# Weight-side block sums of the seven-product down projection moved from the vector engine to GpSimd, with the vector split and the GpSimd work list reordered to match

A Trainium2 kernel in raw Bass, reviewed for correctness before it was run.

## The reference

~~~python
import math
import jax, jax.numpy as jnp
from jax import lax
import numpy as np
D_MODEL = 2048
BATCH = 1
SEQ = 256
DEPTH = 2
CHUNK = 64
HEAD_DIM = 64
ROPE_THETA = 10000.0
EPS = 1e-6
NEG_INF = -1e30
A_HEADS = 8
A_BACK = 8
REL_CLIP = 128
A_WIDTH = A_HEADS * HEAD_DIM
B_HEADS = 16
B_KV_HEADS = 2
B_GROUP = B_HEADS // B_KV_HEADS
WINDOW = 128
B_BACK = WINDOW // CHUNK - 1
B_WIDTH = B_HEADS * HEAD_DIM
B_KV_WIDTH = B_KV_HEADS * HEAD_DIM
C_HEADS = 4
C_DIM = HEAD_DIM
C_VDIM = 2 * HEAD_DIM
C_WIDTH = C_HEADS * C_VDIM
Q_BLOCK = 128
MIX_WIDTH = A_WIDTH + B_WIDTH + C_WIDTH
IN_COLS = [A_WIDTH, A_WIDTH, A_WIDTH, B_WIDTH, B_KV_WIDTH, B_KV_WIDTH, C_WIDTH, C_WIDTH, C_WIDTH]
IN_WIDTH = sum(IN_COLS)
D_FF = 4 * D_MODEL
kernel_name = "hybrid_chunk_streaming_encoder"
def rmsnorm(x, g):
    xf = x.astype(jnp.float32)
    y = xf * lax.rsqrt(jnp.mean(xf * xf, axis=-1, keepdims=True) + EPS)
    return (y * g.astype(jnp.float32)).astype(x.dtype)
def rope_tables(seq, dtype):
    inv_freq = 1.0 / (ROPE_THETA ** (jnp.arange(0, HEAD_DIM, 2, dtype=jnp.float32) / HEAD_DIM))
    ang = jnp.arange(seq, dtype=jnp.float32)[:, None] * inv_freq[None, :]
    ang = jnp.concatenate([ang, ang], axis=-1)
    return jnp.cos(ang).astype(dtype), jnp.sin(ang).astype(dtype)
def apply_rope(x, cos, sin):
    shape = (1, x.shape[1]) + (1,) * (x.ndim - 3) + (x.shape[-1],)
    c, s = cos.reshape(shape), sin.reshape(shape)
    half = x.shape[-1] // 2
    rot = jnp.concatenate([-x[..., half:], x[..., :half]], axis=-1)
    return x * c + rot * s
def chunk_band(t, n_back):
    b, s, h, d = t.shape
    nc = s // CHUNK
    tc = t.reshape(b, nc, CHUNK, h, d)
    pad = jnp.pad(tc, ((0, 0), (n_back, 0), (0, 0), (0, 0), (0, 0)))
    return jnp.concatenate([pad[:, j:j + nc] for j in range(n_back + 1)], axis=2)
def band_valid(nc, n_back):
    c = jnp.arange(nc)[:, None]
    j = jnp.arange(n_back + 1)[None, :]
    return jnp.repeat((c - n_back + j) >= 0, CHUNK, axis=1)
def mixer_chunked_relbias(q, k, v, q_g, k_g, rel_bias):
    b, s, h, d = q.shape
    nc = s // CHUNK
    q = rmsnorm(q, q_g)
    k = rmsnorm(k, k_g)
    qc = q.reshape(b, nc, CHUNK, h, d)
    kb = chunk_band(k, A_BACK)
    vb = chunk_band(v, A_BACK)
    scores = jnp.einsum('bnqhd,bnkhd->bnhqk', qc, kb).astype(jnp.float32) * (d ** -0.5)
    band_len = (A_BACK + 1) * CHUNK
    rel = (A_BACK * CHUNK + jnp.arange(CHUNK))[:, None] - jnp.arange(band_len)[None, :]
    idx = jnp.clip(rel, -REL_CLIP, REL_CLIP) + REL_CLIP
    scores = scores + rel_bias.astype(jnp.float32)[:, idx][None, None]
    valid = band_valid(nc, A_BACK)
    scores = jnp.where(valid[None, :, None, None, :], scores, NEG_INF)
    p = jax.nn.softmax(scores, axis=-1)
    out = jnp.einsum('bnhqk,bnkhd->bnqhd', p.astype(v.dtype), vb)
    return out.reshape(b, s, h * d)
def mixer_swa_sinks(q, k, v, q_g, k_g, sinks, cos, sin):
    b, s, h, d = q.shape
    nc = s // CHUNK
    q = apply_rope(rmsnorm(q, q_g), cos, sin)
    k = apply_rope(rmsnorm(k, k_g), cos, sin)
    qc = q.reshape(b, nc, CHUNK, B_KV_HEADS, B_GROUP, d)
    kb = chunk_band(k, B_BACK)
    vb = chunk_band(v, B_BACK)
    scores = jnp.einsum('bnqhgd,bnjhd->bnhgqj', qc, kb).astype(jnp.float32) * (d ** -0.5)
    valid = band_valid(nc, B_BACK)
    scores = jnp.where(valid[None, :, None, None, None, :], scores, NEG_INF)
    sink = jnp.broadcast_to(
        sinks.astype(jnp.float32).reshape(1, 1, B_KV_HEADS, B_GROUP, 1, 1),
        scores.shape[:-1] + (1,))
    p = jax.nn.softmax(jnp.concatenate([scores, sink], axis=-1), axis=-1)[..., :-1]
    out = jnp.einsum('bnhgqj,bnjhd->bnqhgd', p.astype(v.dtype), vb)
    return out.reshape(b, s, h * d)
def mixer_diff(q, k, v, q_g, k_g, lq1, lk1, lq2, lk2, subln_g, lam_init, cos, sin):
    b, s = q.shape[0], q.shape[1]
    q = apply_rope(rmsnorm(q, q_g), cos, sin)
    k = apply_rope(rmsnorm(k, k_g), cos, sin)
    lam = (jnp.exp(jnp.sum(lq1.astype(jnp.float32) * lk1.astype(jnp.float32)))
           - jnp.exp(jnp.sum(lq2.astype(jnp.float32) * lk2.astype(jnp.float32))) + lam_init)
    outs = []
    for i in range(s // Q_BLOCK):
        kend = (i + 1) * Q_BLOCK
        qi = q[:, i * Q_BLOCK:kend]
        ki = k[:, :kend]
        vi = v[:, :kend]
        scores = jnp.einsum('bqhpd,bkhpd->bhpqk', qi, ki).astype(jnp.float32) * (C_DIM ** -0.5)
        q_chunk = (i * Q_BLOCK + jnp.arange(Q_BLOCK)) // CHUNK
        k_chunk = jnp.arange(kend) // CHUNK
        allowed = k_chunk[None, :] <= q_chunk[:, None]
        scores = jnp.where(allowed[None, None, None], scores, NEG_INF)
        p = jax.nn.softmax(scores, axis=-1)
        diff = p[:, :, 0] - lam * p[:, :, 1]
        outs.append(jnp.einsum('bhqk,bkhd->bqhd', diff.astype(v.dtype), vi))
    out = jnp.concatenate(outs, axis=1)
    out = rmsnorm(out, subln_g) * (1.0 - lam_init)
    return out.reshape(b, s, C_WIDTH)
def setup_inputs(seed: int = 0) -> dict:
    key = jax.random.key(seed)
    ks = jax.random.split(key, 20)
    f32 = jnp.float32
    def nrm(k, shape, scale):
        return jax.random.normal(k, shape, f32) * scale
    def gain(k, shape):
        return 1.0 + 0.02 * jax.random.normal(k, shape, f32)
    L = DEPTH
    return {
        "x": jax.random.normal(ks[0], (BATCH, SEQ, D_MODEL), f32),
        "norm1_g": gain(ks[1], (L, D_MODEL)),
        "w_in": nrm(ks[2], (L, D_MODEL, IN_WIDTH), D_MODEL ** -0.5),
        "a_qnorm_g": gain(ks[3], (L, HEAD_DIM)),
        "a_knorm_g": gain(ks[4], (L, HEAD_DIM)),
        "a_rel_bias": nrm(ks[5], (L, A_HEADS, 2 * REL_CLIP + 1), 0.1),
        "b_qnorm_g": gain(ks[6], (L, HEAD_DIM)),
        "b_knorm_g": gain(ks[7], (L, HEAD_DIM)),
        "b_sinks": nrm(ks[8], (L, B_HEADS), 0.5),
        "c_qnorm_g": gain(ks[9], (L, C_DIM)),
        "c_knorm_g": gain(ks[10], (L, C_DIM)),
        "c_lambda_q1": nrm(ks[11], (L, C_DIM), 0.1),
        "c_lambda_k1": nrm(ks[12], (L, C_DIM), 0.1),
        "c_lambda_q2": nrm(ks[13], (L, C_DIM), 0.1),
        "c_lambda_k2": nrm(ks[14], (L, C_DIM), 0.1),
        "c_subln_g": gain(ks[15], (L, C_VDIM)),
        "w_out": nrm(ks[16], (L, MIX_WIDTH, D_MODEL), MIX_WIDTH ** -0.5),
        "norm2_g": gain(ks[17], (L, D_MODEL)),
        "w_up": nrm(ks[18], (L, D_MODEL, D_FF), D_MODEL ** -0.5),
        "w_down": nrm(ks[19], (L, D_FF, D_MODEL), D_FF ** -0.5),
    }
def reference(x, norm1_g, w_in, a_qnorm_g, a_knorm_g, a_rel_bias, b_qnorm_g, b_knorm_g, b_sinks,
              c_qnorm_g, c_knorm_g, c_lambda_q1, c_lambda_k1, c_lambda_q2, c_lambda_k2, c_subln_g,
              w_out, norm2_g, w_up, w_down):
    b, s, _ = x.shape
    cos, sin = rope_tables(s, x.dtype)
    splits = np.cumsum(IN_COLS)[:-1].tolist()
    for l in range(DEPTH):
        h = rmsnorm(x, norm1_g[l])
        proj = h @ w_in[l]
        aq, ak, av, bq, bk, bv, cq, ck, cv = jnp.split(proj, splits, axis=-1)
        out_a = mixer_chunked_relbias(
            aq.reshape(b, s, A_HEADS, HEAD_DIM), ak.reshape(b, s, A_HEADS, HEAD_DIM),
            av.reshape(b, s, A_HEADS, HEAD_DIM), a_qnorm_g[l], a_knorm_g[l], a_rel_bias[l])
        out_b = mixer_swa_sinks(
            bq.reshape(b, s, B_HEADS, HEAD_DIM), bk.reshape(b, s, B_KV_HEADS, HEAD_DIM),
            bv.reshape(b, s, B_KV_HEADS, HEAD_DIM), b_qnorm_g[l], b_knorm_g[l], b_sinks[l], cos, sin)
        lam_init = 0.8 - 0.6 * math.exp(-0.3 * l)
        out_c = mixer_diff(
            cq.reshape(b, s, C_HEADS, 2, C_DIM), ck.reshape(b, s, C_HEADS, 2, C_DIM),
            cv.reshape(b, s, C_HEADS, C_VDIM), c_qnorm_g[l], c_knorm_g[l],
            c_lambda_q1[l], c_lambda_k1[l], c_lambda_q2[l], c_lambda_k2[l], c_subln_g[l],
            lam_init, cos, sin)
        mixed = jnp.concatenate([out_a, out_b, out_c], axis=-1)
        x = x + mixed @ w_out[l]
        h2 = rmsnorm(x, norm2_g[l])
        x = x + jnp.square(jax.nn.relu(h2 @ w_up[l])) @ w_down[l]
    return x
_drawn_inputs = setup_inputs
def setup_inputs(seed=0):
    import zlib
    import numpy as np
    out = dict(_drawn_inputs(seed))
    spreads = {}
    factors = {'norm1_g': 3.223,
     'a_qnorm_g': 8.0,
     'a_knorm_g': 8.0,
     'a_rel_bias': 6.883,
     'b_qnorm_g': 8.0,
     'b_knorm_g': 8.0,
     'b_sinks': 8.0,
     'c_qnorm_g': 5.85,
     'c_knorm_g': 5.398,
     'c_lambda_q1': 4.092,
     'c_lambda_q2': 3.028,
     'c_lambda_k2': 2.67,
     'c_subln_g': 6.217}
    for name, (base, spread) in spreads.items():
        noise = np.random.default_rng([zlib.crc32(name.encode()), seed]).standard_normal(out[name].shape)
        drawn = base * np.exp(spread * noise) if base else spread * noise
        out[name] = __import__('jax').numpy.asarray(drawn.astype(out[name].dtype))
    for name, factor in factors.items():
        out[name] = (out[name] * factor).astype(out[name].dtype)
    return out
~~~

## The kernel before

This version passed the check below.

Parts that the change does not touch are left out, as marked.

~~~python
from contextlib import ExitStack
import concourse.bass as bass
import numpy as np
from concourse import mybir
F32 = mybir.dt.float32
F32R = mybir.dt.float32r
I32 = mybir.dt.int32
ALU = mybir.AluOpType
ACT = mybir.ActivationFunctionType
AX_X = mybir.AxisListType.X
P = 128
D = 2048
SEQ = 256
DEPTH = 2
CHUNK = 64
HD = 64
EPS = 1e-6
MASKED = -8e30
RT = SEQ // P
KT = D // P
IN_W = 4352
D_FF = 4 * D
CW = 512
REL = 128
RB = 2 * REL + 1
EXT = 384
PROJ = [("Cq", 2816, 512), ("Ck", 3328, 512), ("Cv", 3840, 512), ("Bkv", 2560, 256), ("Bq0", 1536, 512),
        ("Bq1", 2048, 512), ("Aq", 0, 512), ("Ak", 512, 512), ("Av", 1024, 512)]
NPROJ = len(PROJ)
UPC = 8
QK = [0, 1, 3, 4, 5, 6, 7]
ROPED = [0, 1, 3, 4, 5]
PU = NPROJ * UPC
PAIRS_CB, PAIRS_A = [6, 7, 2, 3, 4, 5], [0, 1]
OUT = ([(c, k) for c in (0, 1) for k in PAIRS_CB] + [(c, k) for k in PAIRS_A for c in (0, 1)]
       + [(c, k) for c in (2, 3) for k in PAIRS_CB + PAIRS_A])
OUT_LAST = {c: PU + max(i for i, u in enumerate(OUT) if u[0] == c) for c in range(4)}
UP0 = PU + len(OUT)
LOOP0 = UP0 + 32
LOOPS, LOOP_UNITS = 3, 64
DOWN3 = LOOP0 + LOOPS * LOOP_UNITS
UNITS = DOWN3 + 32
AHEAD = 4
RAWS = 8
FIRST_LOADS = 4
CHUNKS = NPROJ + 4 + 4 + 4 * LOOPS + 2
EVICTIONS = [(CHUNKS - 1) // 2, CHUNKS // 2]
LOOP_EVICTIONS = 2
PAIR_UNITS = 32
KPS = 8
SEVEN = (1, 3, 5, 7)
BLOCKS = {b: [kp % 4 for kp in SEVEN if kp // 4 == b] for b in range(2)}
SEVENS = (LOOPS * 2 + 1) * len(SEVEN)
TURN_OUTS = 9
LAYER_OUTS = LOOPS * TURN_OUTS + 4
TAIL = DOWN3 + 2 * KPS
TURNS = LOOPS + 1
SUMMED_UNITS = list(range(55, 83, 2))
SUMMED_PAIR = [LOOP0 + LOOP_UNITS * i + 16 * d + m for i in range(LOOPS) for d in range(2) for m in (0, 8)]
SUMMED_PAIR += [DOWN3, DOWN3 + 8]
SUMMED_UNITS += SUMMED_PAIR
NEGATED_AHEAD = 6
VECTOR_SPLITS = UNITS - len(SUMMED_UNITS)
POOL_SCALES = {61: 6, 69: 7}
JOBS = 32
PAIRS = JOBS // 2
PAIR_AT = {**{25 + 4 * h: h for h in range(4)}, **{49 + 2 * n: 4 + n for n in range(8)}, **{71 + 2 * n: 12 + n for n in range(4)}}
EXPS = {s + 1: n for s, n in PAIR_AT.items()}
SCORES_AT = {s - (7 <= n <= 12 or n == 15): n for s, n in PAIR_AT.items()}
COMBINE = {s + 3: n for s, n in PAIR_AT.items() if n < 4}
WEIGHT = {s + (1 if n == 4 else 2): n for s, n in PAIR_AT.items() if n >= 4}
EXPS_FIRST = [s for s, n in EXPS.items() if n == 4]
FILLS = 28
PROBS_T = {**{s + 5: n for s, n in PAIR_AT.items() if n < 4},
           **{s + 3 + m: 2 * n - 4 + m for s, n in PAIR_AT.items() if n >= 4 for m in range(2)}}
VALUES = {s + (7 if n < 4 else 7 if n == 11 else 5): n for s, n in PAIR_AT.items()}
MIXES = len(VALUES)
POST_C = {46: 0, 50: 1}
T_USE = {**{n + 3: ("x1", 5 + n) for n in range(3)}, 14: ("qk", 0, 0), 15: ("qk", 0, 1), 23: ("qk", 1, 0), 24: ("qk", 1, 1),
         39: ("qk", 3, 0), 46: ("qk", 4, 0), 47: ("qk", 4, 1), 53: ("qk", 5, 0), 55: ("qk", 5, 1), 57: ("mixC", 6),
         59: ("qk", 6, 0), 61: ("qk", 6, 1), 65: ("mixC", 7), 67: ("qk", 7, 0), 69: ("qk", 7, 1)}
for _c in range(4):
    for _n in range(2):
        T_USE[OUT_LAST[_c] + 2 + 2 * _n + (3 if _c == 1 else 0)] = ("x2", 2 * _c + _n)
for _n in range(4):
    T_USE[DOWN3 + 21 + 2 * _n] = ("x1", _n)
T_USE[DOWN3 + 29] = ("x1", 4)
T_STEPS = sorted(T_USE)
T_NUMBER = {s: n for n, s in enumerate(T_STEPS)}
T_USES = len(T_STEPS)
T_BEFORE = 6
PANEL_STEPS = [s for s in T_STEPS if T_USE[s][0] != "qk"]
PANEL_NUMBER = {s: n for n, s in enumerate(PANEL_STEPS)}
PANELS = len(PANEL_STEPS)
PANELS_BEFORE = 5
PANEL_OF_MIX = {T_USE[s][1]: n for n, s in enumerate(PANEL_STEPS) if T_USE[s][0] == "mixC"}
FIRST_X2 = min(n for n, s in enumerate(PANEL_STEPS) if T_USE[s][0] == "x2")
NORM_AT = {11: (0, 1), 13: (0, 0), 20: (1, 1), 22: (1, 0), 38: (3, 0), 45: (4, 0), 46: (4, 1), 52: (5, 0), 54: (5, 1),
           58: (6, 0), 60: (6, 1), 66: (7, 0), 68: (7, 1)}
NORMS = list(NORM_AT.values())
ROPES = [(0, 0), (1, 0), (3, 0), (3, 1), (4, 0), (4, 1), (5, 0), (5, 1)]
STATS_AT = {8 * c + 7 + 1: c for c in QK}
STATS_EARLY = (56, 64)
EARLY_PANELS = [s for s in PANEL_STEPS if s < UPC]
FIRST_HI = {**{s: [s + 3] for s in range(6)}, 6: [9, 10], 7: [11]}
FIRST_SPLITS = {**{s: [s + 2] for s in range(6)}, 6: [8, 9], 7: [10, 11]}
# ... lines 107 to 110 left out
C_ID, C_MASK, C_MASKB, C_COS, C_SIN, CONSTS = 0, 128, 384, 640, 704, 768
# ... lines 112 to 115 left out
CONST_COS = P
CONST_SIN, CONST_MASK, CONST_MASKB = CONST_COS + 64, CONST_COS + 128, CONST_COS + 132
ON_CHIP = CONST_MASKB + 4
BIG = 3.0e38
# ... lines 120 to 126 left out
def encoder(nc, x_in, norm1_g, w_in, a_qnorm_g, a_knorm_g, a_rel_bias, b_qnorm_g, b_knorm_g, b_sinks, c_qnorm_g,
            c_knorm_g, c_lambda_q1, c_lambda_k1, c_lambda_q2, c_lambda_k2, c_subln_g, w_out, norm2_g, w_up, w_down,
            consts, out):
    with ExitStack() as ctx:
        def sb(name, shape, dt=F32):
            return ctx.enter_context(nc.sbuf_tensor(name, shape, dt))
        def sem(name):
            return ctx.enter_context(nc.semaphore(name))
# ... lines 135 to 144 left out
        with ExitStack() as mlp_only:
            def over(name, shape, dt=F32):
                return mlp_only.enter_context(nc.sbuf_tensor(name, shape, dt))
# ... lines 148 to 165 left out
        with ExitStack() as mlp_only:
            row_scale = mlp_only.enter_context(nc.sbuf_tensor("row_scale", [P, SEQ], F32))
        gains = sb("gains", [P, DEPTH, 4, HD])
        with ExitStack() as mlp_only:
            s_raw = mlp_only.enter_context(nc.sbuf_tensor("s_raw", [P, 2, 4, P], F32))
# ... lines 171 to 184 left out
        psum = ctx.enter_context(nc.psum_tensor("psum", [P, 8, CW], F32))
# ... lines 186 to 188 left out
        ext_dram = nc.dram_tensor("ext_bias", (DEPTH, 8, EXT), F32, kind="Internal").ap()
# ... lines 190 to 254 left out
        H_CHUNKS = 16
        class Place:
            def __init__(self, l, i=None):
                self.l, self.i = l, i
            def at(self, per_layer, n, per_turn=0):
                v = self.l * per_layer + n
                return v if self.i is None else v + self.i * per_turn
            def unit(self, u):
                return self.at(UNITS, u, LOOP_UNITS)
            def evictions(self, chunk):
# ... lines 265 to 326 left out
        def pair_at(pl, u):
# ... lines 328 to 330 left out
            return None
        def seven_at(pl, u):
            at = pair_at(pl, u)
            if at is None or at[2] // 2 not in SEVEN:
# ... lines 335 to 337 left out
        def sevens_after(pl, d):
            return pl.l * SEVENS + (2 * pl.i + d + 1) * len(SEVEN)
        def k_blocks(kp):
            return 8 * (kp // 4) + kp % 4, 8 * (kp // 4) + kp % 4 + 4
        def sums_made(pl, s, part, c, k, lag):
# ... lines 343 to 354 left out
        def load_x(eng, k):
            cols = slice(k * 2 * P, (k + 1) * 2 * P)
            eng.dma_start(x[:, :, cols], x_in[0, :, cols].rearrange("(r p) n -> p r n", p=P)).then_inc(x_loaded[k], 16)
        block = ctx.enter_context(nc.Block())
        @block.sync
        def _(sp):
            def raw_is_free(pl, u):
                if is_summed(pl, u - RAWS):
                    sp.wait_ge(*lo_sum_of(pl, u - RAWS))
                    if has_own_lo(pl, u - RAWS):
                        sp.wait_ge(hi_ready, pl.unit(u - RAWS + 1))
                else:
                    sp.wait_ge(split_done, vector_splits(pl.unit(u - RAWS + 1)) + RAWS)
            def load(pl, u, w, width, offset, cols):
                raw_is_free(pl, u)
                sp.dma_start(raw_ring[:, u % RAWS, :, 0:cols],
                             bass.AP(w.tensor, offset, [[width, P], [P * width, 2], [1, cols]])).then_inc(raw_loaded[u % RAWS], 16)
            def load_proj(pl, u, layer):
                chunk, k, cols = proj_or_out(u % UNITS)
# ... lines 374 to 406 left out
            def load_pair(pl, u, turn, d, m):
                raw_is_free(pl, u)
                row = turn * D + k_blocks(m // 2)[m % 2] * P
                sp.dma_start(raw_ring[:, u % RAWS, :, :].rearrange("p j n -> p (j n)"),
                             bass.AP(w_down.tensor, pl.l * (D_FF * D) + row * D + d * 2 * CW, [[D, P], [1, 2 * CW]])).then_inc(raw_loaded[u % RAWS], 16)
            def mlp(pl, s, part, buf, c, k, n):
                u = s + FIRST_LOADS
# ... lines 414 to 451 left out
        def _(pe):
            def unit_is_split(pl, u):
                if is_summed(pl, u):
                    pe.wait_ge(*lo_sum_of(pl, u))
                else:
                    pe.wait_ge(split_done, vector_splits(pl.unit(u + 1)) + RAWS)
            def rows_unit(pl, u, src, kts, chunk, first, last, cols):
                slot, p, bank = u % AHEAD, chunk % 2, banks(chunk)
                if first and chunk:
                    pe.wait_ge(evicted[p], pl.evictions(chunk))
                if first and not chunk:
                    pe.wait_ge(maxed, pl.at(JOBS, 1))
                    pe.wait_ge(pt_copied, pl.at(FILLS, 1))
                pe.wait_ge(hi_ready, pl.unit(u + 1))
                final = pl.l == DEPTH - 1 and u == UNITS - 1
                tiles = [(j, kt, r) for j, kt in enumerate(kts) for r in range(RT)]
# ... lines 468 to 479 left out
            def up_unit(pl, u, k, chunk):
# ... lines 481 to 483 left out
                if k == 0 and pl.i is not None and chunk == 18:
                    pe.wait_ge(pair_out, pl.at(LAYER_OUTS, 9, TURN_OUTS))
                pe.wait_ge(hi_ready, pl.unit(u + 1))
                tiles = [(2 * k + j, f, slot, j) for j in range(2) for f in range(4)]
                for kt, f, w, j in tiles:
# ... lines 489 to 510 left out
            QUARTERS = [(1, 1), (0, 0), (0, 1), (1, 0)]
            def pair_steps(pl, s, d, m):
# ... lines 513 to 521 left out
                else:
                    pe.wait_ge(hi_ready, pl.unit(s + 1))
                    kt = b if half else a
                    for n, (r, h) in enumerate(QUARTERS):
# ... lines 526 to 532 left out
                    mm.then_inc(unit_done, 1)
            def seven_products(pl, s, d, kp, a, b):
                i, first, last = SEVEN.index(kp), kp == SEVEN[0], kp == KPS - 1
                _, number = seven_at(pl, s)
                if d == 0:
                    pe.wait_ge(s_done, pl.l * 2 * TURNS + 2 * pl.i + kp // 4 + 1)
                if first and d == 0:
                    pe.wait_ge(evicted[0], pl.evictions(18))
# ... lines 541 to 543 left out
                def own():
                    if first and d == 1:
                        pe.wait_ge(totals_out, pl.l * TURNS + pl.i + 1)
                    pe.wait_ge(hi_ready, pl.unit(s + 1))
                    three(psum[:, 0, :], h_tile(a, 0), w_tile(s, 0), first, lambda: unit_is_split(pl, s))
                    three(psum[:, 1, :], s_tile(0), w_tile(s, 1), first).then_inc(unit_done, 2 if swap else 1)
                def quarters():
                    pe.wait_ge(hi_ready, pl.unit(s + 2))
                    mm = three(quarter(0, 0), h_tile(b, 0), w_tile(s + 1, 0), False, lambda: unit_is_split(pl, s + 1))
                    if last:
# ... lines 554 to 565 left out
                products = [(quarter(1, 0), h_tile(b, 1), 2, False), (psum[:, 2, :], s_tile(1), 1, first), (psum[:, 3, :], s_tile(2), 0, first)]
                pe.wait_ge(t_hi_ready, number + 1)
                if last:
                    bank, of, t, _ = products.pop(0)
                    mm = three(bank, of, [t_hi[:, t, :], t_lo[:, t, :]], False, lambda: pe.wait_ge(t_lo_ready, number + 1))
                    mm.then_inc(pair_done, 1)
                for bank, (a_hi, a_lo), t, start in products:
                    pe.matmul(bank, a_hi, t_hi[:, t, :], start=start, stop=False, skip_group_check=True)
                    pe.matmul(bank, a_lo, t_hi[:, t, :], start=False, stop=False, skip_group_check=True)
                pe.wait_ge(t_lo_ready, number + 1)
                for bank, (a_hi, a_lo), t, start in products:
                    mm = pe.matmul(bank, a_hi, t_lo[:, t, :], start=False, stop=True, skip_group_check=True)
# ... lines 578 to 587 left out
            def use_t(pl, s):
                use = T_USE[s]
                if use[0] == "qk":
                    c = use[1]
                    pe.wait_ge(normed, pl.at(len(NORMS), NORMS.index(use[1:]) + 1))
                    if c == 3:
                        blocks = [head_sq[:, r * SEQ + g * P:r * SEQ + (g + 1) * P] for g in range(2) for r in range(RT)]
# ... lines 595 to 708 left out
            def mlp(pl, s, part, buf, c, k, n):
# ... lines 710 to 727 left out
                else:
                    if k == 0 and c == 2:
                        pe.wait_ge(pair_out, pl.l * LAYER_OUTS + LOOPS * TURN_OUTS + 2)
                    if k == 0 and c == 3:
                        pe.wait_ge(totals_out, (pl.l + 1) * TURNS)
# ... lines 733 to 754 left out
        def _(act):
            def split_hi(pl, u, cols=CW):
                act.wait_ge(raw_loaded[u % RAWS], pl.at(16 * UNITS // RAWS, 16 * (u // RAWS + 1), 16 * LOOP_UNITS // RAWS))
                act.wait_ge(unit_done, pl.unit(u + 1))
                seven = seven_at(pl, u)
                if seven is not None and seven[0] == 0:
                    act.wait_ge(t1_ready, seven[1] + 1)
                act.copy(w_hi[:, u % AHEAD, :, 0:cols], raw_ring[:, u % RAWS, :, 0:cols]).then_inc(hi_ready, 1)
                if seven is not None and seven[0] == 1:
                    act.wait_ge(t_raw_ready, seven[1] + 1)
                    if seven[1]:
                        act.wait_ge(sevens_done, seven[1])
                    act.copy(t_hi[:, :, :], t_raw[:, :, :]).then_inc(t_hi_ready, 1)
                if is_summed(pl, u) and not has_own_lo(pl, u):
                    act.activation(w_lo[:, u % AHEAD, :, :], raw_ring[:, u % RAWS, :, :], ACT.Copy, scale=-1.0).then_inc(lo_negated, 1)
            def negate_ahead(pl, u):
                act.wait_ge(raw_loaded[u % RAWS], pl.at(16 * UNITS // RAWS, 16 * (u // RAWS + 1), 16 * LOOP_UNITS // RAWS))
                layer, v = divmod(pl.unit(u), UNITS)
                n = SUMMED_PAIR.index(v)
                if n or layer:
                    act.wait_ge(unit_done, (layer if n else layer - 1) * UNITS + SUMMED_PAIR[n - 1] + 1 + AHEAD)
                act.activation(lo_own[:, :, :], raw_ring[:, u % RAWS, :, :], ACT.Copy, scale=-1.0).then_inc(lo_negated, 1)
            def hi_of_panel(pl, s, n=None):
                if n is None:
# ... lines 779 to 787 left out
            def square_x(pl, which, c, count, waits):
                for s, v in waits:
                    act.wait_ge(s, v)
                for r in range(RT):
                    if count is not None or r:
                        act.wait_ge(x_squared, r if count is None else count + r)
                    act.activation(junk, x[:, r, c * CW:(c + 1) * CW], ACT.Square,
                                   accum_out=x_sums[:, which, r, c:c + 1]).then_inc(x_squared, 1)
            def evict_proj(pl, c):
                name, _, cols = PROJ[c]
                p, bank = c % 2, banks(c)
                act.wait_ge(unit_done, pl.unit(8 * c + 8 + AHEAD))
                if c == 0:
                    act.wait_ge(rstd_ready, pl.at(2, 1))
# ... lines 802 to 884 left out
            def activations(pl, s, part, c, k, n):
                if part == "up" and k == UPC - 1:
                    act.wait_ge(unit_done, pl.unit(s + 1 + AHEAD))
                    act.copy(mlp_t[c % 2][:, :].rearrange("p (f q) -> p f q", f=4), up_banks(n)[:, :, SEQ:2 * SEQ]).then_inc(lo_out, 1)
                late = late_chunk(s, part, c, k, 1)
# ... lines 890 to 903 left out
                    negate_ahead(pl, s + NEGATED_AHEAD)
                if pl.l < DEPTH - 1 or s + AHEAD < UNITS:
                    split_hi(pl, s + AHEAD)
                activations(pl, s, part, c, k, n)
                if s in EXPS_X2:
                    cc = EXPS_X2[s]
                    square_x(pl, 1, cc, pl.at(16, 8 + 2 * cc), [(evicted[(NPROJ + cc) % 2], pl.evictions(NPROJ + cc) + 1)])
                if s in EXPS_X1_LATE and used(pl, s):
                    cc = EXPS_X1_LATE[s]
                    m = CHUNKS - 4 + cc
                    square_x(pl, 0, cc, pl.at(16, 16 + 2 * cc), [(x_summed, pl.l + 1) if cc < 2 else (evicted[m % 2], pl.evictions(m) + 1)])
            def tables():
                act.wait_ge(ext_ready, 1)
                act.dma_start(ext_dram.rearrange("l h n -> (l h) n"), rel_rows[:, 0:EXT]).then_inc(ext_stored, 16)
                act.wait_ge(lam_dot, 1)
                act.activation(lam[:, :], lam[:, :], ACT.Exp).then_inc(lam_exp, 1)
            act.dma_start(const[:, 0:P], consts[:, C_ID:C_ID + P]).then_inc(ident_loaded, 16)
            act.sem_inc(pv_copied, 1)
            start = Place(0)
            for n in range(2):
                hi_of_panel(start, None, n)
                split_hi(start, n)
            split_hi(start, 2)
            for l in range(DEPTH):
                layer_steps(act, l, mix, mlp)
        @block.vector
        def _(dve):
            links = [0]
            def link(ins):
                links[0] += 1
                ins.then_inc(dve_chain, 1)
                dve.wait_ge(dve_chain, links[0])
            def split_lo(pl, u, cols=CW, then=None):
                after = seven_at(pl, u + 1)
                if after is not None and after[0] == 0:
                    first_sums(pl, u + 1)
                if then is not None:
                    then()
                seven = seven_at(pl, u)
                if seven is not None and seven[0] == 0:
                    dve.wait_ge(t2_ready, seven[1] + 1)
                    dve.tensor_tensor(t_raw[:, 2, :], raw_ring[:, (u + 1) % RAWS, 0, :], t_raw[:, 1, :], ALU.subtract).then_inc(t_raw_ready, 1)
                dve.wait_ge(hi_ready, pl.unit(u + 1))
                dve.tensor_tensor(w_lo[:, u % AHEAD, :, 0:cols], raw_ring[:, u % RAWS, :, 0:cols],
                                  w_hi[:, u % AHEAD, :, 0:cols].bitcast(F32), ALU.subtract).then_inc(split_done, 1)
                if after is not None and after[0] == 0:
                    dve.wait_ge(t1_ready, after[1] + 1)
                    dve.tensor_tensor(t_raw[:, 1, :], raw_ring[:, (u + 2) % RAWS, 1, :], raw_ring[:, (u + 1) % RAWS, 1, :],
                                      ALU.subtract).then_inc(t2_ready, 1)
                if seven is not None and seven[0] == 1:
                    if pair_at(pl, u)[1:] == (1, 2 * SEVEN[0] + 1):
                        take_totals(pl, pair_at(pl, u)[0])
                    dve.wait_ge(t_hi_ready, seven[1] + 1)
                    dve.tensor_tensor(t_lo[:, :, :], t_raw[:, :, :], t_hi[:, :, :].bitcast(F32), ALU.subtract).then_inc(t_lo_ready, 1)
            def first_sums(pl, u):
                for v in (u, u + 1):
                    dve.wait_ge(raw_loaded[v % RAWS], pl.at(16 * UNITS // RAWS, 16 * (v // RAWS + 1), 16 * LOOP_UNITS // RAWS))
                number = seven_at(pl, u)[1]
                if number:
                    dve.wait_ge(t_lo_ready, number)
                b11, b12, b22 = raw_ring[:, u % RAWS, 0, :], raw_ring[:, u % RAWS, 1, :], raw_ring[:, (u + 1) % RAWS, 1, :]
                dve.tensor_tensor(t_raw[:, 0, :], b22, b12, ALU.subtract)
                dve.tensor_tensor(b12, b12, b11, ALU.subtract).then_inc(t1_ready, 1)
            def token_sums(b):
                own, _, nb = s_places(b)
                fs = slice(own.start - 8 * b, own.stop - 8 * b, own.step)
                a1, a2 = (t[:, :].rearrange("p (f q) -> p f q", f=4)[:, fs, :] for t in mlp_t)
                a11, a21, a12, a22 = a1[:, :, 0:P], a1[:, :, P:2 * P], a2[:, :, 0:P], a2[:, :, P:2 * P]
                out = [s_raw[:, 0:nb, n, :] for n in range(4)]
                link(dve.tensor_tensor(out[0], a21, a22, ALU.add))
                dve.tensor_tensor(out[2], a11, a21, ALU.subtract)
                link(dve.tensor_tensor(out[1], out[0], a11, ALU.subtract))
                dve.tensor_tensor(out[3], a12, out[1], ALU.subtract).then_inc(s_raw_ready, 1)
            def token_lo(b, count):
                _, where, nb = s_places(b)
                dve.wait_ge(s_hi_ready, count + 1)
                dve.tensor_tensor(s_lo[:, where, :, :], s_raw[:, 0:nb, :, :], s_hi[:, where, :, :].bitcast(F32), ALU.subtract).then_inc(s_done, 1)
            def quarter_x(r, h, d):
                return x[:, r, (2 * d + h) * CW:(2 * d + h + 1) * CW]
            def take_quarters(pl, s, d, which):
                for n in which:
                    if n == 0:
                        dve.wait_ge(unit_done, pl.unit(s + 1 + AHEAD))
                    else:
                        dve.wait_ge(pair_done, pl.at(LOOPS * 6 + 3, 3 * d + n, 6))
                    r, h = [(1, 1), (0, 0), (0, 1), (1, 0)][n]
                    v = quarter_x(r, h, d)
                    dve.tensor_tensor(v, psum[:, 4 + n, :], v, ALU.add).then_inc(pair_out, 1)
            def take_totals(pl, turn):
                dve.wait_ge(sevens_done, pl.l * SEVENS + (2 * turn + 1) * len(SEVEN))
                if turn == 0:
                    dve.tensor_copy(totals[:, :, :], psum[:, 0:4, :]).then_inc(totals_out, 1)
                else:
                    dve.tensor_tensor(totals[:, :, :], psum[:, 0:4, :], totals[:, :, :], ALU.add).then_inc(totals_out, 1)
            def add_sums(q, d, n):
                q1, q5, q6, q7 = (q[:, g, :] for g in range(4))
# ... lines 1000 to 1050 left out
            def panel_lo(pl, s, n=None):
# ... lines 1052 to 1059 left out
                dve.tensor_tensor(lo[:, 2 * k:2 * k + 2, :], panel[:, slot, :, :], hi[:, 2 * k:2 * k + 2, :].bitcast(F32),
                                  ALU.subtract).then_inc(panel_done, 1)
            def row_norm(pl, which):
                dve.wait_ge(x_squared, pl.at(16, 8 if which == 0 else 16))
# ... lines 1064 to 1079 left out
            def rope(pl, c):
# ... lines 1081 to 1085 left out
                dve.wait_ge(rope_ready, pl.l + 1)
                dve.wait_ge(summed, pl.at(len(QK), QK.index(c) + 1))
                dve.tensor_tensor(b_r[:, :, lo], a_r[:, :, hi], table(rope_s, 0, half), ALU.mult)
                link(dve.tensor_tensor(b_r[:, :, hi], a_r[:, :, lo], table(rope_s, half, half), ALU.mult))
# ... lines 1090 to 1092 left out
            def head_norm(pl, c, r):
                dve.wait_ge(head_rstd, pl.at(len(QK), QK.index(c) + 1))
                if c in ROPED and (c, r) in ROPES:
                    dve.wait_ge(roped, pl.at(len(ROPES), ROPES.index((c, 1 if c == 3 else r)) + 1))
                if c == 3:
                    for r in range(RT):
# ... lines 1099 to 1135 left out
            def copy_probs(pl, f):
                dve.wait_ge(pt_ready, pl.at(FILLS, f + 1))
                cols = slice(0, width(2 * f if f < 4 else f + 4))
                dve.tensor_copy(probs_t[:, f % 3, cols], ps_p[:, cols]).then_inc(pt_copied, 1)
            def post_c(pl, part):
                if part == 0:
# ... lines 1142 to 1166 left out
            def pair_lo(pl, n):
                dve.wait_ge(pair_hi, pl.at(PAIRS - 4, n - 3))
                dve.tensor_tensor(ht[1][:, n % 12, :], ps_v[:, 0:SEQ], ht[0][:, n % 12, :].bitcast(F32), ALU.subtract).then_inc(pv_copied, 1)
            def add_out(pl, s):
                c = [c for c in range(4) if OUT_LAST[c] == s][0]
                n, p = NPROJ + c, (NPROJ + c) % 2
                dve.wait_ge(unit_done, pl.unit(s + 1 + AHEAD))
                dve.wait_ge(evicted[p], pl.evictions(n))
                v = x[:, :, c * CW:(c + 1) * CW]
# ... lines 1176 to 1243 left out
            def mlp(pl, s, part, buf, c, k, n):
# ... lines 1245 to 1268 left out
                if part == "down" and k == UPC - 1:
                    p = n % 2
                    final = pl.l == DEPTH - 1 and s == UNITS - 1
                    if not final:
                        dve.wait_ge(unit_done, pl.unit(s + 1 + AHEAD))
                    dve.wait_ge(evicted[p], pl.evictions(n))
                    for r in range(RT):
# ... lines 1276 to 1278 left out
                        if final and r == 1:
                            last.then_inc(row0_out, 1)
                            dve.wait_ge(unit_done, pl.unit(s + 1 + AHEAD))
                        last = dve.tensor_tensor(v, acc[:, 2 * p + r, :], v, ALU.add)
                    last.then_inc(evicted[p], 1)
                if s == UNITS - 1 and more:
                    split_lo(pl, s + AHEAD)
                if part == "up" and k == UPC - 1:
                    v = mlp_t[c % 2][:, :].rearrange("p (f q) -> p f q", f=4)
                    dve.wait_ge(lo_out, pl.at(H_CHUNKS, (c + 1) + (0 if s < LOOP0 else 4), 4))
                    dve.tensor_tensor(v, up_banks(n)[:, :, 0:SEQ], v, ALU.add).then_inc(evicted[n % 2], 1)
                late = late_chunk(s, part, c, k, 0)
# ... lines 1291 to 1305 left out
                if late is not None:
# ... lines 1307 to 1309 left out
                    dve.tensor_tensor(ht[1][:, v, :].rearrange("p k n -> p (k n)"), mlp_t[q % 2][:, :],
                                      ht[0][:, v, :].bitcast(F32).rearrange("p k n -> p (k n)"), ALU.subtract).then_inc(h_done, 1)
                if s in PANEL_NUMBER and used(pl, s):
                    panel_v(pl, s)
# ... lines 1314 to 1361 left out
        def _(pool):
            links = [0]
            def link(ins):
                links[0] += 1
                ins.then_inc(pool_chain, 1)
                pool.wait_ge(pool_chain, links[0])
            def load_rotation():
                pool.dma_start(const[:, CONST_COS:CONST_MASK], consts[:, C_COS:CONSTS]).then_inc(cos_loaded, 16)
                for n, g in enumerate((c_qnorm_g, c_knorm_g, b_knorm_g, b_qnorm_g)):
                    pool.dma_start(gains[:, :, n, :], bass.AP(g.tensor, 0, [[0, P], [HD, DEPTH], [1, HD]])).then_inc(gains_loaded, 16)
            def load_small():
                pool.dma_start(rel_rows[:, 0:RB], a_rel_bias.rearrange("l h n -> (l h) n")).then_inc(rel_loaded, 16)
                for n, g in enumerate((c_lambda_q1, c_lambda_k1, c_lambda_q2, c_lambda_k2)):
                    pool.dma_start(lam_in[:, n * P:(n + 1) * P], bass.AP(g.tensor, 0, [[0, P], [1, P]])).then_inc(lam_loaded, 16)
                for g, row in ((a_qnorm_g, R_AQ), (a_knorm_g, R_AK)):
                    pool.dma_start(rows[row:row + DEPTH, :].rearrange("l (t d) -> l t d", t=2),
                                   bass.AP(g.tensor, 0, [[HD, DEPTH], [0, 2], [1, HD]])).then_inc(rows_loaded, 16)
                pool.dma_start(rows[R_SUB:R_SUB + DEPTH, :], c_subln_g).then_inc(rows_loaded, 16)
                pool.dma_start(rows[R_G2:R_G2 + DEPTH * KT, :], norm2_g.rearrange("l (k p) -> (l k) p", p=P)).then_inc(rows_loaded, 16)
                pool.dma_start(par[:, :, SINK:SINK + 16],
                               bass.AP(b_sinks.tensor, 0, [[0, P], [16, DEPTH], [1, 16]])).then_inc(misc_loaded, 16)
# ... lines 1383 to 1387 left out
                        own = gains[:, l, t, lo:lo + half].unsqueeze(1).to_broadcast([P, RT, half])
                        other = gains[:, l, t, half - lo:HD - lo].unsqueeze(1).to_broadcast([P, RT, half])
                        pool.tensor_tensor(rope_c[:, t, :, lo:lo + half], cos, own, ALU.mult)
                        last = pool.tensor_tensor(rope_s[:, t, :, lo:lo + half], sin, other, ALU.mult)
                link(last)
                pool.sem_inc(rope_ready, 1)
            def rsqrt(dst, sq, n, scale, row=0):
                v = small[:, row, 0:n]
                link(pool.tensor_scalar(v, sq, scale, EPS, ALU.mult, ALU.add))
                return pool.tensor_tensor(dst, v, minus_half[:, 0:n], ALU.pow)
            def head_scale(l, c):
                n = 4 if c == 3 else 16
                pool.wait_ge(summed, Place(l).at(len(QK), QK.index(c) + 1))
                rsqrt(small[:, 8, 0:n], small[:, 5, 0:n], n, 1.0 / HD).then_inc(head_rstd, 1)
            def chunk(l, c):
                heads = 2 if c == 3 else 8
                n = RT * heads * HD
                pl = Place(l)
                v = head_in[:, 0:n]
                t = {0: 0, 1: 1, 3: 2, 4: 3, 5: 3}[c]
                half = HD // 2
                a = v.rearrange("p (r h d) -> p r h d", r=RT, h=heads)
                b = head_sq[:, 0:n].rearrange("p (r h d) -> p r h d", r=RT, h=heads)
                def table(rope, r, lo, m):
                    return rope[:, t, r, lo:lo + m].unsqueeze(1).to_broadcast([P, heads, m])
                for r in range(1 if c < 2 else RT):
                    lo, hi = slice(0, half), slice(half, HD)
                    a_r, b_r = a[:, r], b[:, r]
                    pool.tensor_tensor(b_r[:, :, lo], a_r[:, :, hi], table(rope_s, r, 0, half), ALU.mult)
                    link(pool.tensor_tensor(b_r[:, :, hi], a_r[:, :, lo], table(rope_s, r, half, half), ALU.mult))
                    link(pool.tensor_tensor(a_r, a_r, table(rope_c, r, 0, HD), ALU.mult))
                    pool.tensor_tensor(a_r[:, :, lo], a_r[:, :, lo], b_r[:, :, lo], ALU.subtract)
                    pool.tensor_tensor(a_r[:, :, hi], a_r[:, :, hi], b_r[:, :, hi], ALU.add).then_inc(roped, 1)
            pool.memset(minus_half[:, :], -0.5)
            pool.wait_ge(x_loaded[3], 16)
            load_rotation()
            pool.wait_ge(cos_loaded, 16)
            pool.wait_ge(gains_loaded, 16 * 4)
            for l in range(DEPTH):
                if l:
                    pool.wait_ge(s_done, l * 2 * TURNS)
                rope_tables(l)
                pl = Place(l)
                pool.wait_ge(row_total, pl.l + 1)
                rsqrt(rstd[:, 0, :], small[:, 4, 0:RT], RT, 1.0 / D).then_inc(rstd_ready, 1)
                if l == 0:
                    load_small()
                for c in ROPED:
                    if c == 5:
                        pool.wait_ge(c_summed, pl.l + 1)
                        rsqrt(small[:, 7, 0:8], small[:, 6, 0:8], 8, 1.0 / P, 2).then_inc(c_rstd, 1)
                    head_scale(l, c)
                    chunk(l, c)
                for n, u in enumerate(SUMMED_UNITS):
                    if u in POOL_SCALES:
                        head_scale(l, POOL_SCALES[u])
                    pool.wait_ge(lo_negated, pl.at(len(SUMMED_UNITS), n + 1))
                    pool.dma_start(lo_of(pl, u), raw_ring[:, u % RAWS, :, :],
                                   accum_op=ALU.add).then_inc(lo_sum_of(pl, u)[0], 16)
_INS = ["x", "norm1_g", "w_in", "a_qnorm_g", "a_knorm_g", "a_rel_bias", "b_qnorm_g", "b_knorm_g", "b_sinks", "c_qnorm_g",
        "c_knorm_g", "c_lambda_q1", "c_lambda_k1", "c_lambda_q2", "c_lambda_k2", "c_subln_g", "w_out", "norm2_g", "w_up",
        "w_down"]
def _constants():
    c = np.zeros((P, CONSTS), np.float32)
    c[:, C_ID:C_ID + P] = np.eye(P, dtype=np.float32)
    row = np.arange(P)[:, None] // CHUNK + 2
    col = np.arange(SEQ)[None, :] // CHUNK
    c[:, C_MASK:C_MASK + SEQ] = np.where(col <= row, 0.0, MASKED)
    c[:, C_MASKB:C_MASKB + SEQ] = np.where((col <= row) & (col >= row - 1), 0.0, MASKED)
    inv = (np.float32(1.0) / (np.float32(10000.0) ** (np.arange(0, HD, 2, dtype=np.float32) / np.float32(HD)))).astype(np.float32)
    ang = np.arange(SEQ, dtype=np.float32)[:, None] * inv[None, :]
    half = HD // 2
    for r in range(RT):
        c[:, C_COS + r * half:C_COS + (r + 1) * half] = np.cos(ang[r * P:(r + 1) * P])
        c[:, C_SIN + r * half:C_SIN + (r + 1) * half] = np.sin(ang[r * P:(r + 1) * P])
    return c
def kernel(**inputs):
    import concourse.bacc as _bacc
    from concourse.bass_utils import run_bass_kernel_spmd as _run
    nc = _bacc.Bacc("TRN2", target_bir_lowering=False, num_devices=1)
    arrays, args = {}, []
    for name in _INS + ["consts"]:
        a = np.ascontiguousarray(_constants() if name == "consts" else inputs[name])
        arrays[f"in_{name}_dram"] = a
        args.append(nc.dram_tensor(f"in_{name}_dram", a.shape, mybir.dt.from_np(a.dtype), kind="ExternalInput").ap())
    args.append(nc.dram_tensor("out_0_dram", (1, SEQ, D), F32, kind="ExternalOutput").ap())
    encoder(nc, *args)
    r = _run(nc, [arrays], core_ids=[0])
    return r.results[0]["out_0_dram"]
~~~

## The change

The change takes the four weight combinations that each seven-product pair needs off the vector engine, whose queue is crowded with low-part splits. It computes them on GpSimd as soon as both raw weight tiles have landed. GpSimd merges these sums into its list of accumulating DMAs, using a lead of `SUMS_AHEAD = 7` units against `NEGATED_AHEAD = 6`. The `t1_ready`, `t2_ready` and `t_raw_ready` semaphores keep their meaning, so the scalar and tensor engines need no edits.

~~~diff
--- before.py
+++ after.py
@@ -59,8 +59,10 @@
 SUMMED_PAIR = [LOOP0 + LOOP_UNITS * i + 16 * d + m for i in range(LOOPS) for d in range(2) for m in (0, 8)]
 SUMMED_PAIR += [DOWN3, DOWN3 + 8]
 SUMMED_UNITS += SUMMED_PAIR
 NEGATED_AHEAD = 6
+SUMS_AHEAD = 7
+SEVEN_UNITS = [LOOP0 + LOOP_UNITS * i + 16 * d + 2 * kp for i in range(LOOPS + 1) for d in range(2 if i < LOOPS else 1) for kp in SEVEN]
 VECTOR_SPLITS = UNITS - len(SUMMED_UNITS)
 POOL_SCALES = {61: 6, 69: 7}
 JOBS = 32
 PAIRS = JOBS // 2
@@ -933,38 +935,21 @@
                 links[0] += 1
                 ins.then_inc(dve_chain, 1)
                 dve.wait_ge(dve_chain, links[0])
             def split_lo(pl, u, cols=CW, then=None):
-                after = seven_at(pl, u + 1)
-                if after is not None and after[0] == 0:
-                    first_sums(pl, u + 1)
+                seven = seven_at(pl, u)
+                dve.wait_ge(hi_ready, pl.unit(u + 1))
+                if seven is not None and seven[0] == 1:
+                    dve.wait_ge(t_raw_ready, seven[1] + 1)
+                dve.tensor_tensor(w_lo[:, u % AHEAD, :, 0:cols], raw_ring[:, u % RAWS, :, 0:cols],
+                                  w_hi[:, u % AHEAD, :, 0:cols].bitcast(F32), ALU.subtract).then_inc(split_done, 1)
                 if then is not None:
                     then()
-                seven = seven_at(pl, u)
-                if seven is not None and seven[0] == 0:
-                    dve.wait_ge(t2_ready, seven[1] + 1)
-                    dve.tensor_tensor(t_raw[:, 2, :], raw_ring[:, (u + 1) % RAWS, 0, :], t_raw[:, 1, :], ALU.subtract).then_inc(t_raw_ready, 1)
-                dve.wait_ge(hi_ready, pl.unit(u + 1))
-                dve.tensor_tensor(w_lo[:, u % AHEAD, :, 0:cols], raw_ring[:, u % RAWS, :, 0:cols],
-                                  w_hi[:, u % AHEAD, :, 0:cols].bitcast(F32), ALU.subtract).then_inc(split_done, 1)
-                if after is not None and after[0] == 0:
-                    dve.wait_ge(t1_ready, after[1] + 1)
-                    dve.tensor_tensor(t_raw[:, 1, :], raw_ring[:, (u + 2) % RAWS, 1, :], raw_ring[:, (u + 1) % RAWS, 1, :],
-                                      ALU.subtract).then_inc(t2_ready, 1)
                 if seven is not None and seven[0] == 1:
                     if pair_at(pl, u)[1:] == (1, 2 * SEVEN[0] + 1):
                         take_totals(pl, pair_at(pl, u)[0])
                     dve.wait_ge(t_hi_ready, seven[1] + 1)
                     dve.tensor_tensor(t_lo[:, :, :], t_raw[:, :, :], t_hi[:, :, :].bitcast(F32), ALU.subtract).then_inc(t_lo_ready, 1)
-            def first_sums(pl, u):
-                for v in (u, u + 1):
-                    dve.wait_ge(raw_loaded[v % RAWS], pl.at(16 * UNITS // RAWS, 16 * (v // RAWS + 1), 16 * LOOP_UNITS // RAWS))
-                number = seven_at(pl, u)[1]
-                if number:
-                    dve.wait_ge(t_lo_ready, number)
-                b11, b12, b22 = raw_ring[:, u % RAWS, 0, :], raw_ring[:, u % RAWS, 1, :], raw_ring[:, (u + 1) % RAWS, 1, :]
-                dve.tensor_tensor(t_raw[:, 0, :], b22, b12, ALU.subtract)
-                dve.tensor_tensor(b12, b12, b11, ALU.subtract).then_inc(t1_ready, 1)
             def token_sums(b):
                 own, _, nb = s_places(b)
                 fs = slice(own.start - 8 * b, own.stop - 8 * b, own.step)
                 a1, a2 = (t[:, :].rearrange("p (f q) -> p f q", f=4)[:, fs, :] for t in mlp_t)
@@ -1417,8 +1402,22 @@
                     link(pool.tensor_tensor(b_r[:, :, hi], a_r[:, :, lo], table(rope_s, r, half, half), ALU.mult))
                     link(pool.tensor_tensor(a_r, a_r, table(rope_c, r, 0, HD), ALU.mult))
                     pool.tensor_tensor(a_r[:, :, lo], a_r[:, :, lo], b_r[:, :, lo], ALU.subtract)
                     pool.tensor_tensor(a_r[:, :, hi], a_r[:, :, hi], b_r[:, :, hi], ALU.add).then_inc(roped, 1)
+            def weight_sums(pl, u):
+                number = seven_at(pl, u)[1]
+                for v in (u, u + 1):
+                    pool.wait_ge(raw_loaded[v % RAWS], pl.at(16 * UNITS // RAWS, 16 * (v // RAWS + 1)))
+                b11, b12 = raw_ring[:, u % RAWS, 0, :], raw_ring[:, u % RAWS, 1, :]
+                b21, b22 = raw_ring[:, (u + 1) % RAWS, 0, :], raw_ring[:, (u + 1) % RAWS, 1, :]
+                if number:
+                    pool.wait_ge(t_lo_ready, number)
+                pool.tensor_tensor(t_raw[:, 0, :], b22, b12, ALU.subtract)
+                pool.tensor_tensor(b12, b12, b11, ALU.subtract).then_inc(t1_ready, 1)
+                pool.wait_ge(t1_ready, number + 1)
+                pool.tensor_tensor(t_raw[:, 1, :], b22, b12, ALU.subtract).then_inc(t2_ready, 1)
+                pool.wait_ge(t2_ready, number + 1)
+                pool.tensor_tensor(t_raw[:, 2, :], b21, t_raw[:, 1, :], ALU.subtract).then_inc(t_raw_ready, 1)
             pool.memset(minus_half[:, :], -0.5)
             pool.wait_ge(x_loaded[3], 16)
             load_rotation()
             pool.wait_ge(cos_loaded, 16)
@@ -1437,12 +1436,15 @@
                         pool.wait_ge(c_summed, pl.l + 1)
                         rsqrt(small[:, 7, 0:8], small[:, 6, 0:8], 8, 1.0 / P, 2).then_inc(c_rstd, 1)
                     head_scale(l, c)
                     chunk(l, c)
-                for n, u in enumerate(SUMMED_UNITS):
+                for _, u in sorted([(v - NEGATED_AHEAD, v) for v in SUMMED_UNITS] + [(v - SUMS_AHEAD, v) for v in SEVEN_UNITS]):
+                    if u in SEVEN_UNITS:
+                        weight_sums(pl, u)
+                        continue
                     if u in POOL_SCALES:
                         head_scale(l, POOL_SCALES[u])
-                    pool.wait_ge(lo_negated, pl.at(len(SUMMED_UNITS), n + 1))
+                    pool.wait_ge(lo_negated, pl.at(len(SUMMED_UNITS), SUMMED_UNITS.index(u) + 1))
                     pool.dma_start(lo_of(pl, u), raw_ring[:, u % RAWS, :, :],
                                    accum_op=ALU.add).then_inc(lo_sum_of(pl, u)[0], 16)
 _INS = ["x", "norm1_g", "w_in", "a_qnorm_g", "a_knorm_g", "a_rel_bias", "b_qnorm_g", "b_knorm_g", "b_sinks", "c_qnorm_g",
         "c_knorm_g", "c_lambda_q1", "c_lambda_k1", "c_lambda_q2", "c_lambda_k2", "c_subln_g", "w_out", "norm2_g", "w_up",
~~~

## The check

The check is the build for the chip, then a run in the instruction-level simulator with its race detector on. The run must end, and the outputs must be finite and agree with the reference within bounds. The ways it can end:

A. it passes
B. a data race: two accesses to the same memory (SBUF, PSUM or DRAM) that nothing orders, a PSUM bank conflict among them
C. a semaphore race: a wait that different increments can meet, or an increment or clear that is not ordered with a wait and can change what the wait sees
D. deadlock or hang: instructions wait on each other for ever, whether the build finds the cycle, the simulator stops, or the run times out
E. NaN or inf turns up in an output or on the way
F. wrong values: finite, but they differ from the reference by more than the check allows
G. a read of memory that was never written or still holds another tile's data, or an access out of bounds
H. the build refuses the kernel: no space, an operand or instruction that the hardware rules do not allow, or a check of the builder such as low-precision accumulation
I. the chip stops the program with an error

## The review, before the run

**Counts and numbering.** `UNITS` is 72 + 32 + 32 + 192 + 32 = 360. That is 45 loads per raw slot per layer, so `pl.at(16 * UNITS // RAWS, 16 * (v // RAWS + 1))` is exact with `pl.i` None. `SEVEN_UNITS` has 3·2·4 + 4 = 28 entries, equal to `SEVENS`. Each call adds one to `t1_ready`, `t2_ready` and `t_raw_ready`, matching the `number + 1` waits. Sorting keeps `SUMMED_UNITS` in order, so `SUMMED_UNITS.index(u) + 1` equals the old `n + 1`. The seven units (m = 2, 6, 10, 14) and summed pair units (m = 0, 8) are disjoint.

**GpSimd order and deadlock.** Relative to a turn, the list is: DMA 0, sums 2, sums 6, DMA 8, sums 10, sums 14, DMA 16, sums 18. Sums 6 need `t_lo_ready` from the split of unit 3 at step −1. DMA 8 needs the negation at step 2. Sums 10 need `t_lo_ready` from the split of unit 7 at step 3. Each is available before the scalar engine needs the result, at steps 2, 6 and so on. No cycle appears. `then()` now runs after the split's `hi_ready` wait. The visible `take_quarters` suits that, although its call sites are not shown.

**`t_raw`.** GpSimd writes it after `pool.wait_ge(t_lo_ready, number)`, which follows both readers of the previous sums. The scalar copy and the vector subtraction wait for `t_raw_ready`. The read of `t_raw[:, 1, :]` waits for `t2_ready`. Safe.

**Arithmetic and operands.** The four subtractions match the old ones in operands and order, all fp32 in SBUF. The work is elementwise on the same partitions, so the cross-core hazard in the Trainium skill's "GPSIMD Engine Reference" does not arise.

**In-place `b12`, first direction.** The scalar engine's `split_hi` waits for `t1_ready` before reading it. The vector engine waits for `hi_ready`. Both see the modified tile.

**Raw ring reuse, second unit of the pair.** GpSimd reads `b21` and `b22` from slot (u+1)%8. The vector engine waits for `t_raw_ready` when `seven[0] == 1`, before the subtraction that increments `split_done`. The reload of that slot is therefore ordered after the GpSimd reads.

**Raw ring reuse, first unit of the pair.** This deserves the least trust. `b12`, in slot u%8, is read three times by GpSimd after loading. The third read is `pool.tensor_tensor(t_raw[:, 1, :], b22, b12, ALU.subtract).then_inc(t2_ready, 1)`, issued after `t1_ready` has fired.

The slot is released by `sp.wait_ge(split_done, vector_splits(pl.unit(u - RAWS + 1)) + RAWS)`. For the load of u+8 this means only the split of u. With `seven[0] == 0`, the new `split_lo` waits for `hi_ready` alone. `hi_ready` for u follows `t1_ready`, not `t2_ready`. The chain is t1 → `split_hi(u)` → `split_lo(u)` → `split_done` → DMA into slot u%8. Running beside it is t1 → GpSimd's third read of the same bytes.

Nothing visible joins the two. `t2_ready` is now waited on only by GpSimd. `t_raw_ready` reaches the vector engine only at unit u+1, one `split_done` count too late.

Take m = 2. The load of m = 10 goes into slot 2 and needs only the split of m = 2. Earlier sync-engine waits do not help: the load of m = 8 waits for the accumulate of m = 0, which GpSimd issues before sums 2. The load of m = 18 has the same gap against sums 10.

The old code was ordered: it did the `t_raw[:, 1, :]` subtraction on the vector engine and waited for `t2_ready` in `split_lo(u)` before incrementing `split_done`.

In ordinary timing the GpSimd read probably finishes long before the DMA writes, so the values would likely be right. A detector working from semaphore order should still report the read against the load.

**Early writes to `t_raw`.** GpSimd starts somewhat earlier than the vector engine did. It first passes the `lo_negated` wait for unit `LOOP0`, which follows tensor work well past the attention phase. Any overlay there looks covered.

Chances: A 10%, B 75%, C 2%, D 7%, E 1%, F 2%, G 1%, H 1%, I 1%.

Forecast: B

## The result

The version failed with a data race.

~~~text
RaceCondition: Single-core race (core 0)
WRITE(raw_ring) without proper synchronization with prior op READ(raw_ring) which is Pool instruction #113, but this WRITE is only synchronized with Pool instructions through #112. The current op is SDMA packets on HWDGE queue of SP (qSPDynamicHW) engines 0,1,2,3,4,5,6,7,8,9,10,11,12,13,14,15 (#160 on engine 0).
Prior Instruction I-20791 :  PL TensorTensor wait:S[t1_ready]>=1 out=[dt.float32@t_raw_set+512:[[1536, 128], [1, 512]]] in=[dt.float32@raw_ring_set+3584:[[8192, 128], [1, 512]], dt.float32@raw_ring_set+2560:[[8192, 128], [1, 512]]] op=AluOpType.subtract  update:S[t2_ready]++1
Current Instruction I-363 :  SP DMACopy wait:S[split_done]>=132 out=[dt.float32@raw_ring_set+2048:[[8192, 128], [1, 1024]]] in=[dt.float32@in_w_down_dram_set+2359296:[[2048, 128], [1, 1024]]] queue=qSPDynamicHW mode=Copy oob_is_err=True cce_op=AluOpType.bypass single_packet=False ant_dge_precooked=True  update:S[raw_loaded2]+=16
~~~

## The repair

A later version passed the same check. Against the failing version:

~~~diff
--- before.py
+++ after.py
@@ -932,20 +932,20 @@
         def _(dve):
             links = [0]
             def link(ins):
                 links[0] += 1
                 ins.then_inc(dve_chain, 1)
                 dve.wait_ge(dve_chain, links[0])
             def split_lo(pl, u, cols=CW, then=None):
                 seven = seven_at(pl, u)
                 dve.wait_ge(hi_ready, pl.unit(u + 1))
-                if seven is not None and seven[0] == 1:
-                    dve.wait_ge(t_raw_ready, seven[1] + 1)
+                if seven is not None:
+                    dve.wait_ge(t_raw_ready if seven[0] else t2_ready, seven[1] + 1)
                 dve.tensor_tensor(w_lo[:, u % AHEAD, :, 0:cols], raw_ring[:, u % RAWS, :, 0:cols],
                                   w_hi[:, u % AHEAD, :, 0:cols].bitcast(F32), ALU.subtract).then_inc(split_done, 1)
                 if then is not None:
                     then()
                 if seven is not None and seven[0] == 1:
                     if pair_at(pl, u)[1:] == (1, 2 * SEVEN[0] + 1):
                         take_totals(pl, pair_at(pl, u)[0])
                     dve.wait_ge(t_hi_ready, seven[1] + 1)
                     dve.tensor_tensor(t_lo[:, :, :], t_raw[:, :, :], t_hi[:, :, :].bitcast(F32), ALU.subtract).then_inc(t_lo_ready, 1)
~~~

## Why

**The fault.** `weight_sums` reads the first unit's second half, `b12`, once more after it has announced the in-place update:

`pool.tensor_tensor(b12, b12, b11, ALU.subtract).then_inc(t1_ready, 1)`
`pool.tensor_tensor(t_raw[:, 1, :], b22, b12, ALU.subtract).then_inc(t2_ready, 1)`

The slot of `b12` is given back through `split_done`. For the first unit of a pair, the changed `split_lo` waits only for `hi_ready` before the subtraction that increments `split_done`. After the change, in the code shown, `t2_ready` is waited on by GpSimd alone. Two paths therefore start from `t1_ready`:

- `split_hi(u)` waits for `t1_ready` and increments `hi_ready`. `split_lo(u)` then increments `split_done`, and the sync engine reloads the slot.
- GpSimd reads `b12` and increments `t2_ready`.

Nothing orders the end of the second path before the end of the first. `t_raw_ready` does order it, but the vector engine waits for that only in the split of u+1, one `split_done` count later.

**The message, counted out.** A ring slot is 2·512 = 1024 elements.

- The Pool read at `raw_ring_set+2560` is slot 2, second half. The one at +3584 is slot 3, second half. These are `b12` and `b22`. Its wait `t1_ready>=1` makes the pair number 0.
- `LOOP0` is 72 + 32 + 32 = 136, so the first seven unit is u = 138, and 138 % 8 = 2.
- The load writes `raw_ring_set+2048`, 1024 long, which is all of slot 2. Its source offset 2359296 is row 1152 of 2048 columns, which is block 9. `k_blocks(5)` gives blocks 9 and 13, so m = 10 and the unit is 146 = 138 + 8.
- Of units 0 to 138, 15 are summed (14 odd units from 55 to 81, and 136). That leaves 124 vector splits, and 124 + `RAWS` = 132. So `split_done>=132` asks for exactly the split of unit 138. The body of `vector_splits` is not shown, but its use gives this number.

The message says the load is ordered after Pool #112 but not #113. By code order, #113 is the read above and #112 is the `b12` update that increments `t1_ready`.

**The repair.** One condition changes in `split_lo`:

`dve.wait_ge(t_raw_ready if seven[0] else t2_ready, seven[1] + 1)`

For a first unit the vector engine now waits for the GpSimd read before the subtraction that increments `split_done`. The reload is then ordered after the GpSimd read as well as the split. This is a real ordering and cures the fault. It restores the `t2_ready` wait that the version before the change had ahead of the same subtraction. For a second unit the wait on `t_raw_ready` is the same as in the failing version.

The repaired version passed with everything else in place: `SUMS_AHEAD`, `SEVEN_UNITS`, the sorted work list, the index-based `lo_negated` wait, and `then()` placed after the split. None of these caused the failure.

**Not settled.** The run stopped at the first race. It does not show whether values were wrong, nor whether the same gap would have been reported for later pairs, which run through the same code.

## On a chip

The missing order is real on a chip too: by the DMA page of the Trainium skill, a semaphore wait happens on the issuing sequencer and the DMA engines themselves do not wait on semaphores, so a late GpSimd read could take bytes of unit 146 and silently spoil `t_raw`. The code puts a scalar copy and a vector subtraction before the reload, so the read may well be done first, but the SBUF page says a GpSimd instruction that reads SBUF can be fully blocked by vector instructions with two SBUF inputs, which could delay it. Nothing was run on a chip, so actual harm is not shown.

## The review in hindsight

The review named the cause and the letter. The deciding step was to go past `t_raw` and ask of each ring slot which increment releases it: "`hi_ready` for u follows `t1_ready`, not `t2_ready`", and `t_raw_ready` arrives "one `split_done` count too late". It then gave a concrete pair, the load of m = 10 against the sums of m = 2, which is the pair the message reports.

It also tested whether another wait closed the gap. It checked that the load of m = 8 waits for an accumulate that GpSimd issues before those sums. The comparison with the old `split_lo(u)`, which waited for `t2_ready`, confirmed that an ordering had been dropped.

One statement had no figures behind it: that the read "probably finishes long before the DMA writes". It did not consider that GpSimd can be held off by vector instructions with two SBUF inputs. This did not affect the forecast.

## What to carry to other kernels

When work moves to another engine, list every buffer it reads and find the increment that lets that buffer be overwritten. The old engine's waits or program order may have been the only thing tying the read to that increment. A semaphore raised halfway through a sequence covers at most the accesses up to it, so a later read of the same bytes needs its own ordering before the release. If a semaphore's wait on another engine disappears in the change, ask which buffer release that wait protected.
